# A change to a kernel

A Trainium2 kernel in raw Bass. Each change is traced through the code before it is run; then its result is given, and at the end why.

## The inputs

From the reference program:

~~~python
D_MODEL = 1024
BATCH = 1
SEQ = 512
DEPTH = 2
ATTN_HEAD_DIM = 64
ATTN_HEADS = D_MODEL // 128
ATTN_KV_HEADS = ATTN_HEADS // 4
ROPE_DIM = ATTN_HEAD_DIM // 4
ROPE_THETA = 500000.0
WINDOW = 128
ATTN_BLOCK = 128
MLSTM_HEAD_DIM = 128
MLSTM_HEADS = D_MODEL // 256
MLSTM_CHUNK = 64
CONV_WIDTH = 4
N_EXPERTS = 16
N_GROUPS = 4
EXPERTS_PER_GROUP = N_EXPERTS // N_GROUPS
TOP_K = 2
D_FF_EXPERT = D_MODEL // 2
MOE_BLOCK = 256
EPS = 1e-6
ATTN_Q_W = ATTN_HEADS * ATTN_HEAD_DIM
ATTN_KV_W = ATTN_KV_HEADS * ATTN_HEAD_DIM
MLSTM_W = MLSTM_HEADS * MLSTM_HEAD_DIM
IN_WIDTHS = (ATTN_Q_W, ATTN_KV_W, ATTN_KV_W, 2 * MLSTM_W, MLSTM_W, MLSTM_HEADS, MLSTM_HEADS, MLSTM_W, D_MODEL, D_MODEL)
D_IN = ATTN_Q_W + 2 * ATTN_KV_W + 4 * MLSTM_W + 2 * MLSTM_HEADS + 2 * D_MODEL
kernel_name = "hybrid_swa_mlstm_grouped_moe_trunk"
~~~

The reference program's inputs, by name, type and shape:

~~~text
x: float32 [1, 512, 1024]
c: float32 [1, 1024]
positions: int32 [1, 512]
ada_w: float32 [2, 1024, 6144]
ada_b: float32 [2, 6144]
norm_mix_w: float32 [2, 1024]
norm_ffn_w: float32 [2, 1024]
w_in: float32 [2, 1024, 4872]
b_igate: float32 [2, 4]
b_fgate: float32 [2, 4]
q_norm_w: float32 [2, 64]
k_norm_w: float32 [2, 64]
sinks: float32 [2, 8]
conv_w: float32 [2, 4, 1024]
conv_b: float32 [2, 1024]
mlstm_norm_w: float32 [2, 512]
w_attn_up: float32 [2, 512, 1024]
w_mlstm_up: float32 [2, 512, 1024]
w_out: float32 [2, 1024, 1024]
router_w: float32 [1024, 16]
router_bias: float32 [16]
w_gate: float32 [2, 16, 1024, 512]
w_up: float32 [2, 16, 1024, 512]
w_down: float32 [2, 16, 512, 1024]
~~~

## The kernel

This version passes the check below. Parts that the changes do not touch are left out, as marked.

~~~python
from contextlib import ExitStack
import numpy as np
import concourse.bass as bass
from concourse import mybir
ALU = mybir.AluOpType
ACT = mybir.ActivationFunctionType
F32 = mybir.dt.float32
BF16 = mybir.dt.bfloat16
I32 = mybir.dt.int32
U32 = mybir.dt.uint32
AX = mybir.AxisListType
P = 128
# ... lines 13 to 15 left out
MB = 64
# ... lines 17 to 50 left out
def trunk(nc, x, c, positions, ada_w, ada_b, norm_mix_w, norm_ffn_w, w_in, b_igate, b_fgate,
          q_norm_w, k_norm_w, sinks, conv_w, conv_b, mlstm_norm_w, w_attn_up, w_mlstm_up, w_out,
          router_w, router_bias, w_gate, w_up, w_down, out):
    _, S, D = x.shape
    DEPTH = ada_w.shape[0]
    NT = S // P
    KD = D // P
# ... lines 58 to 63 left out
    DM = 128
    E = router_w.shape[1]
# ... lines 66 to 70 left out
    MAXB = (2 * S + E * (MB - 1)) // MB
    ROWS = (MAXB * MB + P - 1) // P * P
# ... lines 73 to 76 left out
    yd = nc.dram_tensor("expert_results", [ROWS, D], F32).ap()
    xlin = nc.dram_tensor("token_rows", [S, D], F32).ap()
    xsave = nc.dram_tensor("x_kept", [S, D], F32).ap()
    with ExitStack() as ctx:
# ... lines 81 to 83 left out
        xs = sb("x_tokens", [P, NT, D])
        regA = sb("regA", [P, NT * D])
        hT = sb("h_features", [P, KD, S])
        regB = sb("regB", [P, 6 * S])
        regP = sb("regP", [P, 2 * 2 * 512])
        regU = sb("regU", [P, 2 * 516])
        vaug = sb("mlstm_v_and_one", [P, NT, HM, DM + 1])
        merged = sb("merged_features", [P, KD, S])
        xn = regA[:, :].rearrange("p (i d) -> p i d", i=NT)
# ... lines 93 to 96 left out
        qkT = regB[:, :].rearrange("p (c t) -> p c t", c=6)
        hmT = regB[:, 0:4 * S].rearrange("p (c t) -> p c t", c=4)
        num = regB[:, 4 * S:4 * S + HM * (DM + 1)].rearrange("p (h n) -> p h n", h=HM)
        pT = regP[:, :].rearrange("p (b k n) -> p b k n", b=2, k=2)
        ke = regP[:, 0:256].rearrange("p (b n) -> p b n", b=2)
        ex = regP[:, 256:512].rearrange("p (b n) -> p b n", b=2)
        wS = regP[:, 512:768].rearrange("p (b n) -> p b n", b=2)
        icb = regP[:, 768:768 + 2 * (DM + 1)].rearrange("p (b n) -> p b n", b=2)
        cst = regP[:, 1028:1028 + HM * (DM + 1)].rearrange("p (h n) -> p h n", h=HM)
        sqs = regP[:, 1544:1544 + 128]
        prm = regP[0:68, 1024:1024 + P]
        prm2 = regP[0:12, 1700:1700 + 2 * P]
        crow = regP[0:KD, 1024 + P:1024 + 2 * P]
        rt = regP[:, 0:1024]
# ... lines 111 to 114 left out
        conv_u = regU[:, :].rearrange("p (b n) -> p b n", b=2)
        tb = regU[:, 0:1024].rearrange("p (b n) -> p b n", b=2)
        gate_parts = regU[:, 519:519 + S]
        mflat = merged[:, :, :].rearrange("p a b -> p (a b)")
        small = mflat[:, 0:D]
        squares = hT[:, 0:2, :].rearrange("p a b -> p (a b)")
        head_squares = mflat[:, 1024:2048]
        xg = [mflat[0:MB, 0:D], mflat[MB:2 * MB, 0:D]]
        xT = mflat[:, 1024:1024 + KD * MB].rearrange("p (k r) -> p k r", k=KD)
        hsil = mflat[:, 1536:2048]
# ... lines 125 to 130 stand in the diff
        vflat = vaug[:, :, :, :].rearrange("p a b c -> p (a b c)")
        as8 = lambda ap: ap.rearrange("p (k n) -> p k n", k=KD)
        gate_w = [as8(ring[:, 1, :]), as8(ring[:, 3, :]), hT[:, :, :]]
        up_w = [as8(ring[:, 0, :]), as8(ring[:, 4, :]), as8(regA[:, :])]
        down_w = [[ring[:, 2, D * k:D * k + D] for k in range(FC)],
                  [regB[:, D * k:D * k + D] for k in range(FC - 1)] + [vflat[:, 0:D]],
                  [ring[:, 5, D * k:D * k + D] for k in range(FC)]]
        head_w = [as8(ring[:, 0, :]), as8(ring[:, 1, :]), as8(ring[:, 2, :]), hT[:, :, :]]
        ada_home = {"x": as8(xs[:, :, :].rearrange("p i d -> p (i d)")), "A": as8(regA[:, :]), 1: as8(ring[:, 1, :])}
        xtile = regP[:, 1024:2048].rearrange("p (k t) -> p k t", k=KD)
        rl_rows = regU[:, 0:P]
        rwa = regU[:, P:P + KD * 32].rearrange("p (k e) -> p k e", k=KD)
        idx = regU[0:MB, P:P + 32].bitcast(I32)
        idx_at = regU[0:MB, P + 32:P + 34].bitcast(I32)
        logit = regU[:, 448:512]
        lbias = regU[:, P + KD * 32:P + KD * 32 + E]
        mrow = regU[:, 0:1024].rearrange("p (b n) -> p b n", b=2)
        def sum_buf(n):
            buf = regU if n < N_HALVED else regP
            return buf[:, 512 * (n % 2):512 * (n % 2) + 512]
        ident = sb("ident", [P, P])
# ... lines 152 to 164 left out
        io64 = sb("iota64", [P, 64])
        pcol = sb("partition_number", [P, 1])
        nhalf = sb("minus_half", [P, 16])
        pc = sb("param_cols", [P, 96])
# ... lines 169 to 173 left out
        g1bc = sb("g1_rows", [P, D])
        g2bc = sb("g2_rows", [P, 512])
# ... lines 176 to 184 left out
        att = sb("att_small", [P, 2, 32])
# ... lines 186 to 190 left out
        in_block = regU[:, 512:768].bitcast(BF16).rearrange("p (j r) -> p j r", j=2 * NT)
        of_block = regU[:, 768:1024].bitcast(BF16).rearrange("p (j b) -> p j b", j=2 * NT)
        slot_u = sb("slot_index", [P, 2, NT], U32)
# ... lines 194 to 200 stand in the diff
        mix_sems, moe_sems = [], []
        def lsem(name):
# ... lines 203 to 205 left out
        def esem(name):
            s = ctx.enter_context(nc.semaphore(name))
            moe_sems.append(s)
            return s
# ... lines 210 to 218 left out
        head_sum, head_row, head_bc, head_read, param_cols, mod_ready = (gsem(n) for n in (
            "head_sum", "head_row", "head_bc", "head_read", "param_cols", "mod_ready"))
# ... lines 221 to 225 left out
        item_in = {n: lsem(f"{n}_in") for n in ("q", "kv", "mqk0", "mqk1", "mv", "mo", "ga0", "ga1", "ya", "yb",
                                                "gb0", "gb1", "wo0", "wo1")}
        x_kept = gsem("x_kept_out")
        ada_in = {at: lsem(f"ada_in_{at}") for at in ada_home}
        ada_summed, ada_total, ada_read = lsem("ada_summed"), lsem("ada_total"), lsem("ada_read")
        xg_in, y_out, idx_step = [gsem("xg_in0"), gsem("xg_in1")], esem("y_out"), esem("idx_step")
        g2_in, x_back = gsem("g2_in"), gsem("x_back")
        h1_ready, h1_low, h1_high = (lsem(n) for n in ("h1_ready", "h1_low", "h1_high"))
# ... lines 234 to 249 left out
        routed, tables, combined = lsem("routed"), lsem("tables"), esem("combined")
        xt_ready, xt_evac_a, xt_evac_d, gu_ready, sil_ready, hx_ready, ht_ready, ht_evac, y_ready, y_taken = (
# ... lines 252 to 257 stand in the diff
            return ap[bass.ds(l, 1)]
        def cols8(w, l, c0, n):
            return lay(w, l)[:, :, c0:c0 + n].rearrange("a (k p) n -> p (a k) n", p=P)
        SLOT = {"q": 3, "kv": 4, "mqk0": 5, "mqk1": 0, "mv": 1, "mo": 2, "ga0": 3, "ga1": 0, "ya": 1, "yb": 2,
                "gb0": 3, "gb1": 0, "wo0": 4, "wo1": 5}
        COLS = {"q": (AQ, 512), "kv": (AK, 256), "mqk0": (MQK, 512), "mqk1": (MQK + 512, 512), "mv": (MV, 512), "mo": (MO, 512),
# ... lines 264 to 266 left out
        def item(l, name):
# ... lines 268 to 270 left out
            if name in ("wo0", "wo1"):
                r = 512 * int(name[2])
                return slot(name, 4, D), lay(w_out, l)[:, r:r + 512, :].rearrange("a (k p) n -> p (a k) n", p=P)
            return slot(name, 4, D), cols8({"ya": w_attn_up, "yb": w_mlstm_up}[name], l, 0, D)
# ... lines 275 to 281 left out
        def blocks_through(eng, e):
            return eng.value_load(tabs[0:1, bass.ds(e + 32, 1)], min_val=1, max_val=MAXB)
# ... lines 284 to 293 left out
        def wait_reg(eng, sem, value):
            eng.wait_ge(sem, value)
            eng.sem_inc(passed, 1)
# ... lines 297 to 339 left out
        def _(sp):
# ... lines 341 to 359 left out
            with sp.Fori(0, DEPTH) as l:
# ... lines 361 to 366 left out
                sp.dma_start(g2bc[0:64, :], lay(ada_b, l)[:, 5 * D:5 * D + 512].to_broadcast([64, 512])).then_inc(g2_in, 16)
                sp.dma_start(g2bc[64:P, :], lay(ada_b, l)[:, 5 * D + 512:6 * D].to_broadcast([64, 512])).then_inc(g2_in, 16)
                sp.dma_start(xsave.rearrange("(i p) d -> p i d", p=P), xs[:, :, :]).then_inc(x_kept, 16)
# ... lines 370 to 374 left out
                with sp.If(l == 0):
                    sp.wait_ge(zeroed, 2)
                    sp.dma_start(yd.rearrange("(n p) d -> p n d", p=P),
                                 zeros.unsqueeze(1).to_broadcast([P, ROWS // P, D])).then_inc(rows_zeroed, 16)
# ... lines 379 to 404 left out
                def load_down(p, e):
                    if p != 1:
                        sp.dma_start(ring[:, (2, 1, 5)[p], :].rearrange("p (k n) -> p k n", k=FC), of(w_down, l, e)).then_inc(w_dn[p], 16)
                    else:
                        sp.dma_start(regB[:, :].rearrange("p (k n) -> p k n", n=D), of(w_down, l, e)[:, 0:FC - 1, :]).then_inc(w_dn[p], 16)
                        sp.dma_start(down_w[p][FC - 1].unsqueeze(1), of(w_down, l, e)[:, FC - 1:FC, :]).then_inc(w_dn[p], 16)
                def load_expert(p, e):
                    wait_reg(sp, gu_ready, blocks_through(sp, e - BUF))
                    load_gate(p, e)
                    load_up(p, e)
                    wait_reg(sp, y_ready, blocks_through(sp, e - BUF))
# ... lines 416 to 432 left out
                sp.dma_start(xs[:, :, :], xsave.rearrange("(i p) d -> p i d", p=P)).then_inc(x_back, 16)
# ... lines 434 to 445 left out
                sp.wait_ge(xt_ready, 1)
# ... lines 447 to 460 left out
                with sp.If(l < DEPTH - 1):
                    wait_reg(sp, gu_ready, blocks_through(sp, E - 3))
                    load(nxt, "q")
                    load(nxt, "kv")
                    wait_reg(sp, gu_ready, blocks_through(sp, E - 1))
                    wait_reg(sp, y_ready, blocks_through(sp, E - 1))
                with sp.If(l == DEPTH - 1):
                    for i in range(NT):
                        sp.wait_ge(combined, i + 1)
                        sp.dma_start(out[0, P * i:P * i + P, :], xs[:, i, :]).then_inc(out_done, 16)
            sp.wait_ge(out_done, 16 * NT)
        @block.gpsimd
        def _(pool):
            po = nc.gpsimd
# ... lines 475 to 480 left out
            po.memset(wgz[:, :, :], 0.0).then_inc(zeroed, 1)
            pool.wait_ge(zeroed, 1)
            po.memset(cz[:, :, :], 0.0)
            po.memset(zeros, 0.0).then_inc(zeroed, 1)
# ... lines 485 to 492 left out
            po.affine_select(out=mask[:, 0:P], in_=mask[:, 0:P], compare_op=ALU.is_gt, fill=NEG, base=0,
                             pattern=[[1, P]], channel_multiplier=-1)
            po.affine_select(out=mask[:, P:256], in_=mask[:, P:256], compare_op=ALU.is_ge, fill=NEG, base=0,
                             pattern=[[-1, P]], channel_multiplier=1)
            po.affine_select(out=maskT[:, :], in_=maskT[:, :], compare_op=ALU.is_ge, fill=NEG, base=0,
                             pattern=[[1, P]], channel_multiplier=-1)
            po.affine_select(out=triu[:, :], in_=onesb[:, :], compare_op=ALU.is_gt, fill=0.0, base=0,
                             pattern=[[1, P]], channel_multiplier=-1)
            for k in range(8):
                po.memset(thr[:, k:k + 1], float(MB * k) if k else -1.0)
            for g in range(4):
                po.memset(iog[:, g:g + 1], float(g - 8))
            po.iota(pcol[:, :], pattern=[[0, 1]], base=0, channel_multiplier=1, allow_small_or_imprecise_dtypes=True)
            pc_link(po.iota(io64[:, :], pattern=[[1, 64]], base=0, channel_multiplier=0, allow_small_or_imprecise_dtypes=True))
            def power(n, dst, src):
                pool.wait_ge(pow_ask, n)
                w = src.shape[1]
                po.tensor_tensor(dst, src, nhalf[:, 0:w], ALU.pow).then_inc(pow_done, 1)
            def head_power(t):
                for i in range(NT):
                    wait_head(pool, head_sq, t, NT, i + 1)
                    po.tensor_scalar(ss[:, i:i + 1], ss[:, i:i + 1], 1.0 / D, EPS, ALU.mult, ALU.add).then_inc(head_ask, 1)
                    wait_head(pool, head_ask, t, NT, i + 1)
                    po.tensor_tensor(rs[:, i:i + 1], ss[:, i:i + 1], nhalf[:, 0:1], ALU.pow).then_inc(head_pow, 1)
            head_power(0)
            pool.sem_inc(moe_done, 1)
            with pool.Fori(0, DEPTH) as l:
                start_layer(pool, l)
                pool.wait_ge(h1_ready, 2 * NT)
                po.memset(rstack[:, :], 0.0).then_inc(stack_zero, 1)
# ... lines 523 to 526 left out
                for j in range(KD):
                    pool.wait_ge(tb_sum, j + 1)
                    po.tensor_tensor(merged[:, j, :], merged[:, j, :], tb[:, j % 2, :], ALU.add).then_inc(merged_ready, 1)
                for i in range(NT):
                    power(9 + i, rs[:, 4 + i:5 + i], ss[:, 4 + i:5 + i])
                def gather_rows(p, index):
                    po.indirect_dma_start(out=xg[p], out_offset=None, in_=xlin,
                                          in_offset=bass.IndirectOffsetOnAxis(ap=index, axis=0)).then_inc(xg_in[p], 16)
                wait_reg(pool, moe_cleared, l + 1)
                wait_reg(pool, rows_out, l * (16 * NT) + 16 * NT)
                pool.wait_ge(idx_there, 1)
# ... lines 538 to 544 stand in the diff
                    wait_reg(pool, xt_ready, b + 1)
                    with pool.If(b % 2 == 0):
                        po.tensor_copy(idx_at[:, 0:1], idx[:, bass.ds(b + 2, 1)]).then_inc(idx_step, 1)
                        wait_reg(pool, idx_step, b + 1)
                        gather_rows(0, idx_at[:, 0:1])
                    with pool.Else():
# ... lines 551 to 559 stand in the diff
                    head_power(l + 1)
                pool.sem_inc(moe_done, 1)
        @block.scalar
        def _(act):
            ac = nc.scalar
            act.dma_start(xs[:, :, :], x.rearrange("a (i p) d -> p (a i) d", p=P)).then_inc(x_in, 16)
            act.wait_ge(c_cols, 1)
            ac.activation(cz[:, :, 0], ps[2][:, 0:KD], ACT.Silu).then_inc(act_const, 1)
            def square(t, i):
                ac.activation(head_squares, xs[:, i, :], ACT.Square, accum_out=ss[:, i:i + 1]).then_inc(head_sq, 1)
            def normalise(t, i):
                wait_head(act, head_pow, t, NT, i + 1)
                ac.activation(xn[:, i, :], xs[:, i, :], ACT.Copy, scale=rs[:, i:i + 1]).then_inc(head_xn, 1)
            def h1_evac(i):
                act.wait_ge(h1_ready, 2 * i + 1)
                for k in range(4):
                    ins = ac.activation(hT[:, k, P * i:P * i + P], h1_bank(i, 0)[:, P * k:P * k + P], ACT.Identity, scale=A1[:, k:k + 1],
                                        bias=modc[:, k:k + 1])
                ins.then_inc(h1_low, 1)
# ... lines 579 to 590 left out
            normalise(0, NT - 1)
            head_rows(0)
            act.sem_inc(moe_done, 1)
# ... lines 594 to 603 stand in the diff
                    ac.activation(qk_rows[:, i, 0:512], bank[:, :], ACT.Copy)
                    if i >= 1:
                        act.wait_ge(qk_sq, i)
                    ac.activation(small[:, 0:512], bank[:, :], ACT.Square).then_inc(free, 1)
                    if i == 0:
                        h1_evac(2)
                        h1_evac(3)
                    bank, free = ready(act, "kv", i)
# ... lines 612 to 645 left out
                def att_exp(u):
                    n, g = u // HKV, u % HKV
                    lo = 0 if n else P
# ... lines 649 to 734 left out
                for i in range(NT):
# ... lines 736 to 738 left out
                    ac.activation(squares, xs[:, i, :], ACT.Square, accum_out=ss[:, 4 + i:5 + i]).then_inc(ffn_sq, 1)
# ... lines 740 to 744 left out
                    act.dma_start(xlin[P * i:P * i + P, :], xn[:, i, :]).then_inc(rows_out, 16)
                act.wait_ge(z_there, 1)
                ac.activation(rt[:, 0:64], logit, ACT.Exp, scale=-1.0).then_inc(z_there, 1)
# ... lines 748 to 754 stand in the diff
                                             scale=A2[:, k:k + 1], bias=modc[:, 24 + k:25 + k])
                    last.then_inc(xt_evac_a, 1)
                def silu_():
                    ac.activation(hsil[64:P, :], ps[3][0:64, :], ACT.Silu).then_inc(sil_ready, 1)
                def h_evac():
                    ac.activation(hxT[:, :, :].rearrange("p k r -> p (k r)"), ps[4][:, 0:FC * MB], ACT.Copy).then_inc(ht_evac, 1)
                def store_rows(b):
                    wait_reg(act, y_taken, b + 2)
                    for h in range(2):
                        act.dma_start(yd[bass.ds(b * MB, MB), 512 * h:512 * h + 512], yb[64 * h:64 * h + 64, :]).then_inc(y_out, 16)
                act.wait_ge(xt_ready, 1)
                xt_act()
                act.wait_ge(gu_ready, 1)
                silu_()
                act.wait_ge(xt_ready, 2)
# ... lines 770 to 776 stand in the diff
                    xt_act()
# ... lines 778 to 784 stand in the diff
                    for i in range(NT):
                        act.wait_ge(combined, i + 1)
                        square(l + 1, i)
# ... lines 788 to 796 stand in the diff
            te = nc.tensor
            pe.wait_ge(c_in, 16)
            pe.wait_ge(pool_const, 2)
            te.transpose(ps[2][:, 0:KD], crow, ident[0:KD, 0:KD]).then_inc(c_cols, 1)
# ... lines 801 to 808 left out
                    ins = te.matmul(bank[:, q:q + 1], rows[:, P * q:P * q + P], ones[:, 0:1], start=True, stop=True)
                return ins
# ... lines 811 to 818 stand in the diff
                        pe.wait_ge(head_in[j], 16)
                        if j >= 2:
# ... lines 821 to 831 left out
            param_columns(0)
# ... lines 833 to 835 left out
            with pe.Fori(0, DEPTH) as l:
# ... lines 837 to 853 left out
                def h1_transposes(i):
                    wait_reg(pe, head_xn, l * NT + i + 1)
                    if i >= 2:
                        pe.wait_ge(h1_low, i - 1)
                        pe.wait_ge(h1_high, i - 1)
                    for k in range(KD):
                        ins = te.transpose(h1_bank(i, k // 4)[:, P * (k % 4):P * (k % 4) + P], xn[:, i, P * k:P * k + P], ident[:, :])
                        if k % 4 == 3:
                            ins.then_inc(h1_ready, 1)
                def token_group(name, i, w):
                    arrived(pe, name)
                    bank = take(name, i)
                    wv = slot(name, 8, w)
                    for k in range(KD):
                        ins = te.matmul(bank[:, 0:w], hT[:, k, P * i:P * i + P], wv[:, k, :], start=(k == 0), stop=(k == KD - 1))
                    ins.then_inc(pj_ready, 1)
                def feature_group(name, m, rhs, kn, w):
                    part = name if w == D else f"{name}{m // (w // P)}"
# ... lines 872 to 874 left out
                    c0 = P * (m % (w // P))
                    for k in range(kn):
# ... lines 877 to 891 stand in the diff
                    g = k % 4
                    ins = te.matmul(bank[32 * g:32 * g + 32, :], wgz[:, k, :], hT[:, k, :], start=(k < 4), stop=(k >= 4))
                ins.then_inc(pj_ready, 1)
                def qk_transposes(i):
                    pe.wait_ge(qk_ready, i + 1)
                    for name, c0, n in (("qT", 0, 4), ("kT", 4, 2)):
                        bank = take(name, i)
                        for m in range(n):
                            ins = te.transpose(bank[:, P * m:P * m + P], qk_rows[:, i, P * (c0 + m):P * (c0 + m) + P], ident[:, :])
# ... lines 901 to 921 left out
                def att_ptrans(u):
# ... lines 923 to 926 left out
                    for kb in range(0 if n else 1, 2):
                        for h in range(4):
                            ins = te.transpose(att_t[kb][:, P * h:P * h + P], prob[:, u % 2, h, P * kb:P * kb + P], ident[:, :])
# ... lines 930 to 963 left out
                for h in range(HM):
                    bank = take("mubc", h)
                    te.matmul(bank[:, :], ident[0:HM, h:h + 1].to_broadcast([HM, P]), rows4[:, 5, :], start=True, stop=True).then_inc(pj_ready, 1)
# ... lines 967 to 1081 left out
                for j in range(2 * NT):
                    ins = te.matmul(ps[7][0:MB, P:P + 64], in_block[:, j, :], of_block[:, j, :], start=(j == 0), stop=(j == 2 * NT - 1))
                ins.then_inc(idx_sum, 1)
                pe.wait_ge(tables, 1)
                nb = te.value_load(tabs[0:1, 47:48], min_val=E, max_val=MAXB)
                start_experts(pe, l)
                nb1 = te.value_load(tabs[0:1, 48:49], min_val=E - 1, max_val=MAXB - 1)
                rows_before = [te.value_load(tabs[0:1, 50 + p:51 + p], min_val=0, max_val=DEPTH * 16 * (MAXB // 2 + 1)) for p in range(2)]
                def x_transposes(p):
                    for k in range(KD):
                        ins = te.transpose(ps[(2, 6)[k % 2]][:, MB * k:MB * k + MB], xg[p][:, P * k:P * k + P],
                                           ident[MB * p:MB * p + MB, MB * p:MB * p + MB])
                    ins.then_inc(xt_ready, 1)
                def gate_up(p):
# ... lines 1096 to 1099 left out
                    ins.then_inc(gu_ready, 1)
                def h_transposes(b):
                    wait_reg(pe, hx_ready, b + 1)
                    for k in range(FC):
                        ins = te.transpose(ps[4][:, MB * k:MB * k + MB], hx[:, P * k:P * k + P], ident[0:MB, 0:MB])
                    ins.then_inc(ht_ready, 1)
                def down(p):
# ... lines 1107 to 1110 left out
                    ins.then_inc(y_ready, 1)
                def in_buffer(e, products, sems, each, held):
# ... lines 1113 to 1115 left out
                    with pe.If(e % BUF == 0):
                        there(0)
                    with pe.Else():
                        with pe.If(e % BUF == 1):
# ... lines 1120 to 1124 left out
                pe.wait_ge(xt_evac_a, 1)
                pe.wait_ge(xt_evac_d, 1)
                pe.wait_ge(w_gu[0], 32)
# ... lines 1128 to 1133 stand in the diff
                    e0 = te.value_load(tabs[0:1, bass.ds(b, 1)], min_val=0, max_val=E - 1)
                    pe.wait_ge(xt_evac_a, b + 2)
                    pe.wait_ge(xt_evac_d, b + 2)
                    in_buffer(e1, gate_up, w_gu, (32, 32, 32), (0, 0, 0))
                    with pe.If(b % 2 == 0):
# ... lines 1139 to 1141 left out
                        wait_reg(pe, xg_in[1], rows_before[1] + (b // 2) * 16 + 32)
                        x_transposes(1)
                    pe.wait_ge(ht_evac, b + 1)
# ... lines 1145 to 1157 stand in the diff
            ve = nc.vector
            cstep = [0]
            def clink(ins):
# ... lines 1161 to 1164 left out
            clink(ve.tensor_tensor(fold[:, :], ident[:, 0:E], ident[:, 32:32 + E], ALU.add))
            clink(ve.tensor_tensor(fold[:, :], fold[:, :], ident[:, 64:64 + E], ALU.add))
            clink(ve.tensor_tensor(fold[:, :], fold[:, :], ident[:, 96:96 + E], ALU.add))
# ... lines 1168 to 1176 left out
            def hlink(ins):
                hn[0] += 1
                ins.then_inc(head_step, 1)
                dve.wait_ge(head_step, hn[0])
# ... lines 1181 to 1188 stand in the diff
                ve.sem_inc(mod_ready, 1)
            head_cols(0)
            ve.sem_inc(head_read, 1)
            for j in range(HEAD_ADA):
                dve.wait_ge(head_bc, j + 1)
                hlink(ve.tensor_copy(modc[:, 4 * j:4 * j + 4], ps[2 + j % 2][:, 0:4]))
# ... lines 1195 to 1197 left out
            def h1_evac(i):
                dve.wait_ge(h1_ready, 2 * i + 2)
                for k in range(4, KD):
                    ins = ve.tensor_scalar(hT[:, k, P * i:P * i + P], h1_bank(i, 1)[:, P * (k - 4):P * (k - 4) + P], A1[:, k:k + 1], modc[:, k:k + 1],
                                           ALU.mult, ALU.add)
# ... lines 1203 to 1209 stand in the diff
            for f in range(HALF):
                ins = ve.tensor_scalar(rt[:, 64:96].rearrange("p (i f) -> p i f", f=HALF)[:, :, f], rt[:, 4:8], float(inv[f]), None, ALU.mult)
            hlink(ins)
            parts, rest = [], 2.0 * np.pi
            for bits in (8, 8, 8):
                e = np.floor(np.log2(rest)) - (bits - 1)
                parts.append(float(np.floor(rest / 2.0 ** e) * 2.0 ** e))
                rest -= parts[-1]
            parts.append(float(rest))
            BIG = 12582912.0
            hlink(ve.tensor_copy(rt[:, 96:128], rt[:, 64:96]))
            for off, shift, last in ((64, 0.0, 0.0), (96, 0.25, float(np.pi / 2))):
                a, k = rt[:, off:off + 32], rt[:, 128:160]
                hlink(ve.tensor_scalar(k, a, float(1.0 / (2.0 * np.pi)), shift, ALU.mult, ALU.add))
                hlink(ve.tensor_scalar(k, k, BIG, None, ALU.add))
                hlink(ve.tensor_scalar(k, k, -BIG, None, ALU.add))
                for part in parts:
                    hlink(ve.scalar_tensor_tensor(a, k, -part, a, ALU.mult, ALU.add))
# ... lines 1228 to 1233 stand in the diff
                asks = [0]
                def link(ins):
# ... lines 1236 to 1242 left out
                def mod_chunk(n):
# ... lines 1244 to 1251 left out
                    elif j in (10, 11):
                        r = 64 * (j - 10)
                        wait_reg(dve, g2_in, l * 32 + 32)
                        link(ve.tensor_tensor(g2bc[r:r + 64, :], bank[r:r + 64, :], g2bc[r:r + 64, :], ALU.add))
# ... lines 1256 to 1258 left out
                    if not ahead and j == 9:
                        link(ve.tensor_tensor(modc[:, 24:40], modc[:, 24:40], pc[:, 80:96], ALU.add))
                        link(ve.scalar_tensor_tensor(A2[:, :], modc[:, 32:40], 1.0, pc[:, 72:80], ALU.add, ALU.mult))
# ... lines 1262 to 1272 left out
                ve.tensor_scalar(wmc[:, :], pc[:, 48:52], 0.5, None, ALU.mult)
                h1_evac(2)
                h1_evac(3)
# ... lines 1276 to 1320 left out
                def att_max(u):
                    nb_, g = u // HKV, u % HKV
                    lo = 0 if nb_ else P
# ... lines 1324 to 1335 left out
                def att_norm(u):
                    nb_ = u // HKV
                    lo = 0 if nb_ else P
# ... lines 1339 to 1415 left out
                def m_state(u):
# ... lines 1417 to 1424 left out
                    kv = ps[6 + u % 2][:, 0:DM + 1]
# ... lines 1426 to 1492 left out
                for i in range(NT):
                    for h in range(2):
# ... lines 1495 to 1497 left out
                        ve.tensor_tensor(xs[:, i, 512 * h:512 * h + 512], xs[:, i, 512 * h:512 * h + 512], regP[:, 0:512], ALU.add).then_inc(x_upd, 1)
# ... lines 1499 to 1558 left out
                link(ve.tensor_scalar(o1, o1, 1.0, None, ALU.is_le))
# ... lines 1560 to 1567 left out
                cmp, nbk, cum, base, cnt = r(532, 128), r(660, 16), r(676, 16), r(692, 16), r(708, 64)
# ... lines 1569 to 1572 left out
                link(ve.tensor_tensor_scan(cum, ones[:, 0:E], nbk, 0.0, ALU.mult, ALU.add))
                link(ve.tensor_tensor(base, cum, nbk, ALU.subtract))
                link(ve.scalar_tensor_tensor(by_token(cnt), base.unsqueeze(1).to_broadcast([P, NT, E]), float(MB), by_token(bank[:, 0:64]),
                                             ALU.mult, ALU.add))
                lo, hi = r(776, 4), r(772, 4)
                link(ve.scalar_tensor_tensor(ms, cnt, 1.0, one, ALU.add, ALU.mult))
                ve.tensor_reduce(hi, by_token(ms), AX.X, ALU.max)
                link(ve.tensor_reduce(lo, by_token(ms), AX.X, ALU.add))
                link(ve.tensor_tensor(lo, lo, hi, ALU.subtract))
                block, row = r(780, 2 * NT), r(788, 2 * NT)
                link(ve.tensor_scalar(block, r(772, 2 * NT), 1.0 / MB, 0.5 / MB - 0.5 - 1.0 / MB, ALU.mult, ALU.add))
                link(ve.tensor_scalar(block, block, BIG, None, ALU.add))
                link(ve.tensor_scalar(block, block, -BIG, None, ALU.add))
                link(ve.scalar_tensor_tensor(row, block, -float(MB), r(772, 2 * NT), ALU.mult, ALU.add))
                ve.scalar_tensor_tensor(in_block, io64[:, :].unsqueeze(1).to_broadcast([P, 2 * NT, 64]), 1.0,
                                        row.unsqueeze(2).to_broadcast([P, 2 * NT, 64]), ALU.add, ALU.is_equal)
                at_block, at_tile = of_block[:, :, 0:32], of_block[:, :, 32:64]
                link(ve.tensor_tensor(at_block, io64[:, 0:32].unsqueeze(1).to_broadcast([P, 2 * NT, 32]),
                                      block.unsqueeze(2).to_broadcast([P, 2 * NT, 32]), ALU.is_equal))
                link(ve.tensor_tensor(at_tile.rearrange("p (k i) b -> p k i b", k=2), at_block.rearrange("p (k i) b -> p k i b", k=2),
                                      io64[:, 0:NT].unsqueeze(1).unsqueeze(3).to_broadcast([P, 2, NT, 32]), ALU.mult))
# ... lines 1594 to 1596 left out
                link(ve.tensor_copy(r(800, 32)[0:MB], ps[7][0:MB, P:P + 32]))
                link(ve.scalar_tensor_tensor(idx[:, :], ps[7][0:MB, P + 32:P + 64], float(P), r(800, 32)[0:MB], ALU.mult, ALU.add))
                ve.sem_inc(idx_there, 1)
                tb32, first = regP[0:1, 1152:1664], regP[0:1, 1664:1696]
                link(ve.tensor_tensor(tb32.rearrange("p (b e) -> p b e", e=E), cum[0:1, :].unsqueeze(1).to_broadcast([1, 32, E]),
                                      io64[0:1, 0:32].unsqueeze(2).to_broadcast([1, 32, E]), ALU.is_le))
# ... lines 1603 to 1608 stand in the diff
                ve.sem_inc(tables, 1)
                half = rows_seen[:, 2:3]
                link(ve.tensor_scalar(half, cum[0:1, E - 1:E], 0.5, -0.25, ALU.mult, ALU.add))
# ... lines 1612 to 1614 left out
                link(ve.tensor_scalar(rows_seen[:, 3:4], cum[0:1, E - 1:E], 16.0, 16.0, ALU.mult, ALU.add))
                link(ve.tensor_tensor(rows_seen[:, 3:4], rows_seen[:, 3:4], half, ALU.subtract))
                for k, at in ((1, hi), (0, lo)):
                    ins = ve.tensor_scalar(slot_u[:, k, :], at, 1.0, None, ALU.subtract)
                link(ins)
                for k, at in enumerate((lo, hi)):
                    link(ve.tensor_tensor(by_token(big), by_token(ms), at.unsqueeze(2).to_broadcast([P, NT, E]), ALU.is_equal))
                    link(ve.tensor_tensor(big, big, s_, ALU.mult))
                    link(ve.tensor_reduce(wsel[:, k, :], by_token(big), AX.X, ALU.add))
                link(ve.tensor_tensor(red, wsel[:, 0, :], wsel[:, 1, :], ALU.add))
                link(ve.reciprocal(red, red))
                link(ve.tensor_tensor(wsel[:, :, :], wsel[:, :, :], red.unsqueeze(1).to_broadcast([P, 2, NT]), ALU.mult))
# ... lines 1627 to 1681 stand in the diff
_INS = ["x", "c", "positions", "ada_w", "ada_b", "norm_mix_w", "norm_ffn_w", "w_in", "b_igate", "b_fgate",
        "q_norm_w", "k_norm_w", "sinks", "conv_w", "conv_b", "mlstm_norm_w", "w_attn_up", "w_mlstm_up",
        "w_out", "router_w", "router_bias", "w_gate", "w_up", "w_down"]
# ... lines 1685 to 1697 left out
~~~

## The check

Each version is built for the chip and then run in the instruction-level simulator with its race detector on. The run must end, and the outputs must be finite and agree with the reference within bounds. A version can fail by a data race, a semaphore race, a deadlock, NaN or inf, wrong values, a read of memory that it has not written, or a refusal by the build. The simulator fills memory that was never written with NaN and refuses most reads of bytes that still belong to an earlier tile. The race detector takes semaphore waits and drains, with what follows from them, as order. Queue order serves between TensorE's matmuls and transposes, except in the row-tile case below; on another engine it does not order a compute instruction's write after an earlier compute instruction's read, whatever the distance. It also counts as data races, when nothing orders them, two engines on one PSUM bank and 32-partition quadrant, reads included; two matmuls from different row tiles of one tiling mode into one bank and quadrant; and two Pool instructions in which different Q7 cores both read or both write the same 16 partitions, the cores being counted from each operand's start partition. A wait on an engine's compute instruction covers its earlier compute instructions. Most reads of SBUF or PSUM bytes last written under another tensor's name are refused, padding included.

## Change 1, to the kernel above

~~~diff
--- before.py
+++ after.py
@@ -125,6 +125,10 @@
         hx = mflat[0:MB, 2048:2560]
         hxT = mflat[:, 2560:2560 + FC * MB].rearrange("p (k r) -> p k r", k=FC)
         yb = mflat[:, 3072:3584]
+        kept = [mflat[:, 3584:4096], yb]
+        picks = regU[:, 256:1024].rearrange("p (i n) -> p i n", i=NT)
+        pick_part = [regP[:, 512 * k:512 * k + 512].rearrange("p (i a r) -> p i a r", i=NT, a=2) for k in range(2)]
+        pickT = [regP[:, 512 * a:512 * a + 512] for a in range(2)]
         rows4 = mflat[0:HM, D:D + 6 * S].rearrange("p (r t) -> p r t", r=6)
         zeros = vaug[:, :, :, :].rearrange("p a b c -> p (a b c)")[:, 0:D]
         yg = [hT[:, :, :].rearrange("p a b -> p (a b)").rearrange("p (i d) -> p i d", i=NT), xn]
@@ -194,7 +198,11 @@
         wsel = sb("gate_weights", [P, 2, NT])
         tabs = sb("block_tables", [1, 64], I32)
         rows_seen = tabs[0:1, 56:60].bitcast(F32)
+        kept_at = att[:, 0, 0:16].rearrange("p (a k i) -> p a k i", a=2, k=2)
+        kept_from = att[:, 0, 16:17]
+        wfar = att[:, 1, 0:8].rearrange("p (k i) -> p k i", k=2)
         ps = [ctx.enter_context(nc.psum_tensor(f"bank{b}", [P, 512], F32)) for b in range(8)]
+        kept_bank = [ps[0:2], ps[2:4], ps[6:8], ps[0:2]]
         pj = ps[0:2]
         att_s = [ps[2], ps[3]]
         att_t = [ps[4], ps[5]]
@@ -252,6 +260,8 @@
             esem(n) for n in ("xt_ready", "xt_evac_a", "xt_evac_d", "gu_ready", "sil_ready", "hx_ready",
                               "ht_ready", "ht_evac", "y_ready", "y_taken"))
         w_gu = [esem(f"w_gate_up{p}") for p in range(BUF)]
+        picks_step, picks_built, picks_turned, picks_taken, kept_ready, kept_read = (esem(n) for n in (
+            "picks_step", "picks_built", "picks_turned", "picks_taken", "kept_ready", "kept_read"))
         DN = (16, 32, 16)
         out_done, passed = gsem("out_done"), gsem("passed")
         def lay(ap, l):
@@ -538,7 +548,6 @@
                 gather_rows(0, idx[:, 0:1])
                 gather_rows(1, idx[:, 1:2])
                 pool.wait_ge(tables, 1)
-                nb = po.value_load(tabs[0:1, 47:48], min_val=E, max_val=MAXB)
                 nb1 = po.value_load(tabs[0:1, 48:49], min_val=E - 1, max_val=MAXB - 1)
                 start_experts(pool, l)
                 with pool.Fori(0, nb1) as b:
@@ -551,9 +560,10 @@
                         po.tensor_copy(idx_at[:, 1:2], idx[:, bass.ds(b + 2, 1)]).then_inc(idx_step, 1)
                         wait_reg(pool, idx_step, b + 1)
                         gather_rows(1, idx_at[:, 1:2])
-                for k in range(2):
-                    wait_reg(pool, y_out, (nb if k else blocks_through(po, E - 2)) * 32 + 32)
-                    for i in range(NT):
+                nb2 = po.value_load(tabs[0:1, 49:50], min_val=E - 2, max_val=MAXB - 2)
+                wait_reg(pool, y_out, nb2 * 32 + 32)
+                for i in range(NT):
+                    for k in range(2):
                         po.indirect_dma_start(out=yg[k][:, i, :], out_offset=None, in_=yd,
                                               in_offset=bass.IndirectOffsetOnAxis(ap=slot_u[:, k, i:i + 1], axis=0)).then_inc(yg_in[k][i], 16)
                 with pool.If(l < DEPTH - 1):
@@ -594,10 +604,10 @@
             start_layer(act, 0)
             act.wait_ge(mod_ready, 1)
             h1_evac(0)
-            h1_evac(1)
             act.wait_ge(angles, 1)
             ac.activation(sinr[:, :, :].rearrange("p i f -> p (i f)"), rt[:, 64:96], ACT.Sin).then_inc(act_const, 1)
             ac.activation(cosr[:, :, :].rearrange("p i f -> p (i f)"), rt[:, 96:128], ACT.Sin).then_inc(act_const, 1)
+            h1_evac(1)
             with act.Fori(0, DEPTH) as l:
                 for i in range(NT):
                     bank, free = ready(act, "q", i)
@@ -748,7 +758,7 @@
                 act.wait_ge(tables, 1)
                 nb = ac.value_load(tabs[0:1, 47:48], min_val=E, max_val=MAXB)
                 start_experts(act, l)
-                nb1 = ac.value_load(tabs[0:1, 48:49], min_val=E - 1, max_val=MAXB - 1)
+                nb2 = ac.value_load(tabs[0:1, 49:50], min_val=E - 2, max_val=MAXB - 2)
                 def xt_act():
                     for k in range(0, KD, 2):
                         last = ac.activation(xT[:, k, :], ps[2][:, MB * k:MB * k + MB], ACT.Identity,
@@ -770,7 +780,7 @@
                 xt_act()
                 act.wait_ge(ht_ready, 1)
                 h_evac()
-                with act.Fori(0, nb1) as b:
+                with act.Fori(0, nb2) as b:
                     act.wait_ge(gu_ready, b + 2)
                     silu_()
                     act.wait_ge(xt_ready, b + 3)
@@ -778,7 +788,12 @@
                     act.wait_ge(ht_ready, b + 2)
                     h_evac()
                     store_rows(b)
-                store_rows(nb1)
+                act.wait_ge(gu_ready, nb)
+                silu_()
+                act.wait_ge(xt_ready, nb + 1)
+                xt_act()
+                act.wait_ge(ht_ready, nb)
+                h_evac()
                 with act.If(l < DEPTH - 1):
                     start_layer(act, l + 1)
                     wait_reg(act, mod_ready, l + 2)
@@ -788,9 +803,10 @@
                         wait_head(act, head_sq, l + 1, NT, i + 1)
                         if i:
                             normalise(l + 1, i - 1)
-                        if i >= 2:
-                            h1_evac(i - 2)
+                        if i == 2:
+                            h1_evac(0)
                     normalise(l + 1, NT - 1)
+                    h1_evac(1)
                 act.sem_inc(moe_done, 1)
         @block.tensor
         def _(pe):
@@ -811,8 +827,8 @@
             def param_columns(t):
                 wait_head(pe, params_in, t, 7 * 16, 7 * 16)
                 for r in range(2):
-                    te.transpose(ps[2][:, P + 16 * r:P + 16 * r + 12], prm2.rearrange("t (p r) -> t r p", r=2)[:, r, :], ident[0:12, 0:12])
-                te.transpose(ps[2][:, 0:68], prm, ident[0:68, 0:68]).then_inc(param_cols, 1)
+                    te.transpose(ps[7][:, P + 16 * r:P + 16 * r + 12], prm2.rearrange("t (p r) -> t r p", r=2)[:, r, :], ident[0:12, 0:12])
+                te.transpose(ps[7][:, 0:68], prm, ident[0:68, 0:68]).then_inc(param_cols, 1)
             def head_mods():
                 for j in range(HEAD_ADA + 1):
                     if j < HEAD_ADA:
@@ -877,15 +893,16 @@
                         ins = te.matmul(bank[:, :], wv[:, k, c0:c0 + P], rhs[:, k, :], start=(k == 0), stop=(k == kn - 1))
                     ins.then_inc(pj_ready, 1)
                 h1_transposes(0)
-                h1_transposes(1)
                 for i in range(NT):
                     pe.wait_ge(h1_low, i + 1)
                     pe.wait_ge(h1_high, i + 1)
                     token_group("q", i, 512)
                     if i == 0:
+                        h1_transposes(1)
                         h1_transposes(2)
+                    token_group("kv", i, 256)
+                    if i == 0:
                         h1_transposes(3)
-                    token_group("kv", i, 256)
                 bank = take("gates")
                 wait_reg(pe, spreads_in, l * 8 * 16 + 8 * 16)
                 for k in range(KD):
@@ -1128,6 +1145,11 @@
                 gate_up(0)
                 wait_reg(pe, xg_in[1], rows_before[1] + 16)
                 x_transposes(1)
+                pe.wait_ge(picks_built, 1)
+                for a in range(2):
+                    for i in range(NT):
+                        ins = te.transpose(ps[a][:, P * i:P * i + P], picks[:, i, MB * a:MB * a + P], ident[:, :])
+                ins.then_inc(picks_turned, 1)
                 h_transposes(0)
                 with pe.Fori(0, nb1) as b:
                     e1 = te.value_load(tabs[0:1, bass.ds(b + 1, 1)], min_val=0, max_val=E - 1)
@@ -1145,13 +1167,30 @@
                     pe.wait_ge(y_taken, b + 1)
                     in_buffer(e0, down, w_dn, DN, HELD)
                     h_transposes(b + 1)
+                with pe.If(l < DEPTH - 1):
+                    param_columns(l + 1)
                 pe.wait_ge(ht_evac, nb)
                 pe.wait_ge(y_taken, nb)
                 last = (E - 1) % BUF
                 wait_reg(pe, w_dn[last], (l + 1) * (HELD[last] * DN[last]))
                 down(last)
-                with pe.If(l < DEPTH - 1):
-                    param_columns(l + 1)
+                def kept_rows(i, a):
+                    for h in range(2):
+                        ins = te.matmul(kept_bank[i][h][:, :], pickT[(a + h) % 2][64 * h:64 * h + 64, P * i:P * i + P], kept[a][64 * h:64 * h + 64, :],
+                                        start=(a == 0), stop=(a == 1))
+                    if a == 1:
+                        ins.then_inc(kept_ready, 1)
+                pe.wait_ge(picks_taken, 1)
+                kept_rows(0, 0)
+                kept_rows(1, 0)
+                pe.wait_ge(y_taken, nb + 1)
+                kept_rows(0, 1)
+                kept_rows(1, 1)
+                for i in (2, 3):
+                    if i == 3:
+                        pe.wait_ge(kept_read, 1)
+                    kept_rows(i, 0)
+                    kept_rows(i, 1)
                 pe.sem_inc(moe_done, 1)
         @block.vector
         def _(dve):
@@ -1181,8 +1220,8 @@
             def head_cols(t):
                 wait_head(dve, param_cols, t, 1, 1)
                 ve.tensor_copy(pc[:, 72:96].rearrange("p (m r) -> p m r", r=2),
-                               ps[2][:, P:P + 32].rearrange("p (r m) -> p m r", r=2)[:, 0:12, :])
-                hlink(ve.tensor_copy(pc[:, 0:68], ps[2][:, 0:68]))
+                               ps[7][:, P:P + 32].rearrange("p (r m) -> p m r", r=2)[:, 0:12, :])
+                hlink(ve.tensor_copy(pc[:, 0:68], ps[7][:, 0:68]))
             def head_mod(raw):
                 hlink(ve.tensor_tensor(modc[:, 0:16], raw, pc[:, 52:68], ALU.add))
                 hlink(ve.scalar_tensor_tensor(A1[:, :], modc[:, 8:16], 1.0, pc[:, 0:8], ALU.add, ALU.mult))
@@ -1203,7 +1242,6 @@
                 ins.then_inc(h1_high, 1)
             start_layer(dve, 0)
             h1_evac(0)
-            h1_evac(1)
             dve.wait_ge(pos_in, 16)
             hlink(ve.tensor_copy(rt[:, 4:8], rt[:, 0:4].bitcast(I32)))
             inv = np.power(np.float32(THETA), -(np.arange(0, ROPE, 2, dtype=np.float32) / np.float32(ROPE)), dtype=np.float32)
@@ -1228,6 +1266,7 @@
                 hlink(ve.tensor_scalar(a, a, last, None, ALU.add))
                 hlink(ve.tensor_scalar(a, a, 3.1415925, -3.1415925, ALU.min, ALU.max))
             ve.sem_inc(angles, 1)
+            h1_evac(1)
             dve.wait_ge(act_const, 3)
             with dve.Fori(0, DEPTH) as l:
                 n = [0]
@@ -1603,6 +1642,7 @@
                 link(ve.tensor_reduce(first, tb32.rearrange("p (b e) -> p b e", e=E), AX.X, ALU.add))
                 ve.tensor_copy(tabs[0:1, 0:32], first)
                 ve.tensor_copy(tabs[0:1, 32:48], cum[0:1, :])
+                ve.tensor_scalar(tabs[0:1, 49:50], cum[0:1, E - 1:E], 2.0, None, ALU.subtract)
                 link(ve.tensor_scalar(tabs[0:1, 48:49], cum[0:1, E - 1:E], 1.0, None, ALU.subtract))
                 link(ve.tensor_tensor(rows_seen[:, 0:2], rows_seen[:, 0:2], rows_seen[:, 2:4], ALU.add))
                 link(ve.tensor_copy(tabs[0:1, 50:52], rows_seen[:, 0:2]))
@@ -1627,55 +1667,116 @@
                 start_experts(dve, l)
                 nb = ve.value_load(tabs[0:1, 47:48], min_val=E, max_val=MAXB)
                 nb1 = ve.value_load(tabs[0:1, 48:49], min_val=E - 1, max_val=MAXB - 1)
+                nb2 = ve.value_load(tabs[0:1, 49:50], min_val=E - 2, max_val=MAXB - 2)
                 def xt_dve():
                     for k in range(1, KD, 2):
                         last = ve.tensor_scalar(xT[:, k, :], ps[6][:, MB * k:MB * k + MB], A2[:, k:k + 1], modc[:, 24 + k:25 + k], ALU.mult, ALU.add)
                     last.then_inc(xt_evac_d, 1)
-                def y_row():
-                    ve.tensor_tensor(yb, ps[5][:, :], g2bc[:, :], ALU.mult).then_inc(y_taken, 1)
+                def y_row(to):
+                    ve.tensor_tensor(to, ps[5][:, :], g2bc[:, :], ALU.mult).then_inc(y_taken, 1)
+                def h_row():
+                    ve.tensor_tensor(hx, ps[3][64:P, :], hsil[64:P, :], ALU.mult).then_inc(hx_ready, 1)
+                def build_picks():
+                    ve.tensor_scalar(kept_from, cum[:, E - 1:E], float(MB), -2.0 * MB, ALU.mult, ALU.add).then_inc(picks_step, 1)
+                    dve.wait_ge(picks_step, 1)
+                    for k, at in enumerate((lo, hi)):
+                        for a in range(2):
+                            ve.tensor_scalar(kept_at[:, a, k, :], at, kept_from, 1.0 + MB * a, ALU.subtract, ALU.subtract)
+                        ins = ve.scalar_tensor_tensor(wfar[:, k, :], at, kept_from, wsel[:, k, :], ALU.is_le, ALU.mult)
+                    ins.then_inc(picks_step, 1)
+                    dve.wait_ge(picks_step, 2)
+                    for k in range(2):
+                        for i in range(NT):
+                            for a in range(2):
+                                ins = ve.tensor_scalar(pick_part[k][:, i, a, :], io64[:, :], kept_at[:, a, k, i:i + 1], wsel[:, k, i:i + 1],
+                                                       ALU.is_equal, ALU.mult)
+                    ins.then_inc(picks_step, 1)
+                    dve.wait_ge(picks_step, 3)
+                    ve.tensor_tensor(picks[:, :, 0:P].rearrange("p i (a r) -> p i a r", a=2), pick_part[0], pick_part[1], ALU.add)
+                    ve.tensor_tensor(picks[:, :, P:P + MB], pick_part[0][:, :, 0, :], pick_part[1][:, :, 0, :], ALU.add).then_inc(picks_built, 1)
                 ve.sem_inc(y_taken, 1)
                 ve.sem_inc(y_out, 32)
                 dve.wait_ge(xt_ready, 1)
                 xt_dve()
+                build_picks()
                 dve.wait_ge(sil_ready, 1)
-                ve.tensor_tensor(hx, ps[3][64:P, :], hsil[64:P, :], ALU.mult).then_inc(hx_ready, 1)
+                h_row()
                 dve.wait_ge(xt_ready, 2)
                 xt_dve()
-                with dve.Fori(0, nb1) as b:
+                dve.wait_ge(picks_turned, 1)
+                for a in range(2):
+                    ins = ve.tensor_copy(pickT[a], ps[a][:, :])
+                ins.then_inc(picks_taken, 1)
+                with dve.Fori(0, nb2) as b:
                     dve.wait_ge(sil_ready, b + 2)
                     dve.wait_ge(ht_ready, b + 1)
-                    ve.tensor_tensor(hx, ps[3][64:P, :], hsil[64:P, :], ALU.mult).then_inc(hx_ready, 1)
+                    h_row()
                     dve.wait_ge(xt_ready, b + 3)
                     xt_dve()
                     dve.wait_ge(y_ready, b + 1)
                     dve.wait_ge(y_out, b * 32 + 32)
-                    y_row()
-                dve.wait_ge(y_ready, nb)
-                dve.wait_ge(y_out, nb * 32)
-                y_row()
-                def combine(k, i):
+                    y_row(yb)
+                dve.wait_ge(sil_ready, nb)
+                dve.wait_ge(ht_ready, nb1)
+                h_row()
+                dve.wait_ge(xt_ready, nb + 1)
+                xt_dve()
+                dve.wait_ge(y_ready, nb1)
+                y_row(kept[0])
+                def far(k, i):
                     dve.wait_ge(yg_in[k][i], l * 16 + 16)
-                    hlink(ve.scalar_tensor_tensor(xs[:, i, :], yg[k][:, i, :], wsel[:, k, i:i + 1], xs[:, i, :], ALU.mult, ALU.add))
+                    hlink(ve.scalar_tensor_tensor(xs[:, i, :], yg[k][:, i, :], wfar[:, k, i:i + 1], xs[:, i, :], ALU.mult, ALU.add))
+                def near(i):
+                    dve.wait_ge(kept_ready, i + 1)
+                    for h in range(2):
+                        ins = ve.tensor_tensor(xs[:, i, 512 * h:512 * h + 512], xs[:, i, 512 * h:512 * h + 512], kept_bank[i][h][:, :], ALU.add)
+                    hlink(ins)
+                    ve.sem_inc(kept_read, 1)
+                def last_row():
+                    dve.wait_ge(y_ready, nb)
+                    dve.wait_ge(y_out, nb2 * 32 + 32)
+                    y_row(kept[1])
+                def whole():
+                    ve.sem_inc(combined, 1)
                 ve.sem_clear(head_step)
                 with dve.If(l < DEPTH - 1):
                     hn[0] = 0
                     head_cols(l + 1)
                     head_mod(modn[:, :])
-                    for i in range(NT):
-                        combine(0, i)
-                    for i in range(NT):
-                        combine(1, i)
-                        ve.sem_inc(combined, 1)
+                    far(0, 0)
+                    far(1, 0)
+                    last_row()
+                    far(0, 1)
+                    near(0)
+                    whole()
+                    near(1)
+                    near(2)
+                    far(1, 1)
+                    whole()
+                    near(3)
                     start_layer(dve, l + 1)
                     h1_evac(0)
+                    for i in (2, 3):
+                        far(0, i)
+                        far(1, i)
+                        whole()
                     h1_evac(1)
                 with dve.If(l == DEPTH - 1):
                     hn[0] = 0
-                    for i in range(NT):
-                        combine(0, i)
-                    for i in range(NT):
-                        combine(1, i)
-                        ve.sem_inc(combined, 1)
+                    far(0, 0)
+                    far(1, 0)
+                    last_row()
+                    far(0, 1)
+                    near(0)
+                    whole()
+                    far(1, 1)
+                    near(1)
+                    whole()
+                    for i in (2, 3):
+                        far(0, i)
+                        far(1, i)
+                        near(i)
+                        whole()
                 dve.sem_inc(moe_done, 1)
 def program(nc, args):
     trunk(nc, *args)
~~~

### Trace

1. The diff, hunk by hunk.
 - New views: `kept` (merged 3584:4096 and yb), `picks` (regU 256:1024), `pick_part` and `pickT` (regP 0:1024).
 - New `kept_at`, `kept_from` and `wfar` in att; `kept_bank` over ps[0:2], ps[2:4], ps[6:8], ps[0:2].
 - Six new esems.
 - Pool: `nb` dropped; one y_out wait at nb2*32+32; gathers ordered by i, then k.
 - ACT: h1_evac(1) after the sines; block loop to nb2 plus an unrolled tail; no store of the last two blocks; h1_evac(0) at i == 2, h1_evac(1) at the end.
 - PE: param_columns in ps[7] and earlier; h1_transposes(1) and h1_transposes(3) moved; picks transposes; kept_rows.
 - DVE: h1_evac(1) later; tabs[49]; build_picks; pickT copies; split tail; far/near; `h1_evac(0)` between near(3) and far(0, 2).

2. Are the selection values right? `at` is slot+1 and kept_from = 64*(nb-2). With nb = 20, kept_from = 1152. Slot 1151 has at = 1152, so is_le gives 1 and it is far. Slot 1152 has kept_at for a = 0 equal to 1153-1152-1 = 0, so io64 column 0 matches and wfar is 0. Slot 1216 gives a = 1, r = 0. No slot counts twice.

3. Do the pick halves match the kept rows? picks columns are block 0, block 1, block 0. pickT[0] holds block 0 on partitions 0-63 and block 1 on 64-127; pickT[1] is reversed. `pickT[(a + h) % 2][64 * h:...]` gives block 0 for (0,0) and (0,1), block 1 for (1,0) and (1,1). Each bank keeps one row tile: h = 0 on even banks, h = 1 on odd. start at a = 0 and stop at a = 1 make one group per bank.

4. Does build_picks overwrite its own inputs? Whatever region `r` names, lo, hi and cum are read before `dve.wait_ge(picks_step, 2)`, and pick_part is written after it. pickT overlays pick_part after picks_turned, which follows picks_built and so covers the adds. regU 256:1024 holds in_block and of_block, whose PE read ended at idx_sum; idx sits at 128:160 and idx_at at 160:162, outside picks.

5. Block counts with nb = 20: nb1 = 19, nb2 = 18. y_taken is seeded to 1; 18 loop rows give 19, kept[0] gives 20 = nb, kept[1] gives 21. PE waits nb before the last down and nb+1 before kept_rows(0, 1). y_out is 32 + 18*32 = 608 = nb2*32+32, the value Pool and last_row wait for. x_transposes are 2+19 = 21 and evacuations 2+18+1 = 21.

6. Can kept_rows meet readers of its banks? ps[2] is read by xt_act, which comes before the h_evac counted by ht_evac nb. ps[6] and ps[3] are read by xt_dve and h_row before the y_taken that reaches nb. ps[7] is read by head_cols before last_row, and kept_rows(2, 0) follows nb+1. The reuse of ps[0:2] at i = 3 waits kept_read 1. These close.

7. Do the early gathers hit weights in use? Expert 14 uses hT and regA (14 % 3 = 2). Its last block may be nb-2. The store of block nb-3 needs down(nb-3), and PE issues gate_up(nb-2) before that. A wait on the down covers the earlier matmuls, so the gate and up weights are finished.

8. Do the moved h1 transposes deadlock? At l = 0, PE does transposes 0, q0, 1, 2, kv0, then 3, which needs h1_low and h1_high at 2. ACT and DVE reach h1_evac(1) after the angles, which wait on no later PE work. h1_transposes(2) needs only count 1. No cycle appears.
 At the boundary, DVE h1_evac(0) needs h1_ready 2, hence head_xn for tile 0. ACT normalises tile 0 at its i = 1, after combined 2, and DVE signals that before near(3). That closes too.

9. What does that early evacuation write? DVE order for l = 0 is `near(3)`, `start_layer(dve, l + 1)`, `h1_evac(0)`, then `far(0, i)`, `far(1, i)` for i in (2, 3). The evacuation is `ve.tensor_scalar(hT[:, k, P * i:P * i + P], ...)` for k = 4..7 with i = 0: flat hT columns 2048:2176, 2560:2688, 3072:3200, 3584:3712.
 The first gather buffer is `yg = [hT[:, :, :]....rearrange("p (i d) -> p i d", i=NT), xn]`. With hT at 8*512 = 4096 columns and NT = 4, yg[0][:, 2, :] is 2048:3072 and yg[0][:, 3, :] is 3072:4096. All four written strips lie inside them. ACT's half, k = 0..3, falls in tiles 0 and 1, whose far reads have finished.

10. Does a wait order the gathers of tiles 2 and 3 before the DVE write? They increment yg_in[0][2] and yg_in[0][3]. The printed waits on these are inside far(0, 2) and far(0, 3), which come after h1_evac(0). DVE has by then waited only for tiles 0 and 1. The chain through head_xn includes Pool's power after the gathers were issued, but issue is not completion; the Trainium skill's DMA page says only the full semaphore count shows that data has landed. start_layer's body is left out, but its printed callers use it as a layer gate; the visible gather semaphores are not its arguments.

11. Even if the gathers landed first, far(0, 2) would multiply h1 features of the next layer by wfar in columns 0:128 and 512:640, and likewise tile 3. xs for the second layer would be wrong. If they land later, hT loses h1 for tile 0. Either way two writers share bytes: the indirect DMA and DVE. DEPTH = 2, so the l < DEPTH-1 branch is taken once.

12. Is the xn side similar? yg[1][:, i, :] is xn tile i; normalise(i) follows combined i+1, after far(1, i). That half is ordered.

13. Weighing: the selection, bank and count checks close. The DVE evacuation of h1 tile 0 into hT columns of yg[0] tiles 2 and 3, without a wait on their gathers, stands in the taken branch on every run. The race detector should report it before any comparison; wrong values would be the result behind it.

Verdict before the run: it fails with a data race (chance of passing: 4 in 100).

### Result

The version failed with a data race.

~~~text
RaceCondition: Single-core race (core 0)
WRITE(h_features) without proper synchronization with prior op WRITE(h_features) that updates yg_in0_2 to 16, but this WRITE only waited on yg_in0_2 >= 0. The prior op is SDMA packets on SWDGE queue 0 (qPoolDynamic) engines 0,1,2,3,4,5,6,7,8,9,10,11,12,13,14,15 (#27 on engine 0).
Prior Instruction I-820 :  PL DMACopy out=[dt.float32@h_features_set+2048:[[4096, 128], [1, 1024]]] in=[dt.float32@expert_results_set:[[1024, 2048], [1, 1024]], dt.uint32@slot_index_set+2:[[8, 128], [1, 1]], R[Pool_last_index_818]] queue=qPoolDynamic mode=Copy oob_is_err=True cce_op=AluOpType.bypass single_packet=False ant_dge_precooked=False  update:S[yg_in0_2]+=16
Current Instruction I-4845 : DVE TensorScalarPtr wait:S[h1_ready]>=2 out=[dt.float32@h_features_set+2048:[[4096, 128], [1, 128]]] in=[dt.float32@bank5_set:[[512, 128], [1, 128]], dt.float32@scale1_set+4:[[8, 128], [1, 1]], dt.float32@mod_cols_set+4:[[48, 128], [1, 1]]] op0=AluOpType.mult reverse0=False op1=AluOpType.add reverse1=False apply_transpose=False is_tensor_scalar_addr=False is_scalar_tensor_tensor=False is_tensor_tensor_scan=False negate_second_output=False 
~~~

## Trying a fix

Steps 9 and 10 found it: I-4845 is `h1_evac(0)`, k = 4, reading bank5 after h1_ready 2; I-820 is the `yg[0]` tile-2 gather at h_features+2048. The patch puts the yg_in waits and far reads first; tile 3 and k = 5 to 7 share the slip.

~~~diff
--- before.py
+++ after.py
@@ -1756,9 +1756,9 @@
                     near(3)
                     start_layer(dve, l + 1)
-                    h1_evac(0)
                     for i in (2, 3):
                         far(0, i)
                         far(1, i)
                         whole()
+                    h1_evac(0)
                     h1_evac(1)
                 with dve.If(l == DEPTH - 1):
~~~

Each `far` waits for its gather, and its `hlink` waits for the read to finish, before either DVE evacuation writes hT. ACT gets combined 3 and 4 without h1_high, while `h1_evac(0)` needs only the earlier head_xn, so no cycle appears. PE reaches ps[0:2] and the later transposes after h1_high, still behind `near(3)`. The left-out layer gate and loads could hide a second race, but the printed order closes. Chance of passing: 84 in 100.

The patched version passed the check.

The pass confirms that the moved evacuation no longer races, for this input and in the simulator only; the patched version was not run on a chip. The patch cures the fault and gives up DVE's half of tile 0's evacuation before the far reads of tiles 2 and 3. `far(1, i)` reads xn, so by the printed order moving just `far(0, 2)` and `far(0, 3)` ahead of `h1_evac(0)` would serve (not run). "needs only the earlier head_xn" is false: PE first passes `pe.wait_ge(kept_read, 1)`, met by `near(0)`.

## Why change 1 failed

The rule behind the message: a write to bytes that an earlier, outstanding DMA also writes must come after a wait or drain that covers that DMA (here a wait on its semaphore would do), made directly or through an order that follows from one. Before the change all `combine(0, i)` calls preceded both DVE evacuations, and their waits supplied that order.

By inference a chip would be harmed too. The Trainium skill's DMA page says only the full increment shows landed data. A late gather overwrites h1; after an early one, the far reads add h1 features, times wfar, into xs (not run).

The trace in hindsight. The trace's forecast was right. Steps 9 and 10 decided it. The patched version's pass bears out, in the simulator, the closing of steps 2 to 7 and 12, whose lines it keeps. In step 8 the boundary order changed: the far reads of tiles 2 and 3 come before DVE's `h1_evac(0)`, and no cycle arose. Step 10 took `start_layer` as a layer gate from its callers, step 7 used the gate and up order around left-out lines; step 4 left the region behind `r` open.

To carry over. When a write is moved ahead of the last reads of a gather, compare its bytes with every view of the same tensor that an outstanding DMA fills. Where they overlap, find the wait or drain that covers that DMA, such as a wait on its semaphore, or an order that follows from one, and the last read of its data, before the write.
